# A change to a kernel

A Trainium2 kernel in raw Bass. Each change is traced through the code before it is run; then its result is given, and at the end why.

## The inputs

From the reference program:

~~~python
D_MODEL = 1024
BATCH = 1
SEQ = 512
DEPTH = 2
DEC_BATCH = 8
DEC_SEQ = 4
PAST_LEN = 4096
PAGE_SIZE = 128
MIX_WIDTH = D_MODEL
H_GLA = 4
DV_GLA = (MIX_WIDTH // 2) // H_GLA
DK_GLA = DV_GLA // 2
GATE_RANK = 16
GATE_TEMP = 16.0
H_RET = 4
DK_RET = (MIX_WIDTH // 2) // H_RET
DV_RET = DK_RET
D_FF = ((8 * D_MODEL // 3 + 127) // 128) * 128
CHUNK = 64
ROPE_BASE = 10000.0
EPS = 1e-6
PROJ_SIZES = (H_GLA * DK_GLA, H_GLA * DK_GLA, H_GLA * DV_GLA, H_GLA * DV_GLA, GATE_RANK,
              H_RET * DK_RET, H_RET * DK_RET, H_RET * DV_RET, H_RET * DV_RET)
PROJ_COLS = sum(PROJ_SIZES)
kernel_name = "hymba_gla_retnet_macaron_step"
_drawn_inputs = setup_inputs
def setup_inputs(seed: int = 0) -> dict:
    key = jax.random.key(seed)
    ks = jax.random.split(key, 16)
    f = jnp.float32
    nrm = lambda k, shape, s: jax.random.normal(k, shape, f) * s
    return {
        "x_prompt": nrm(ks[0], (BATCH, SEQ, D_MODEL), 1.0),
        "x_sample": nrm(ks[1], (DEC_BATCH, DEC_SEQ, D_MODEL), 1.0),
        "state_gla": nrm(ks[2], (DEPTH, DEC_BATCH, H_GLA, DK_GLA, DV_GLA), 2.0),
        "state_ret": nrm(ks[3], (DEPTH, DEC_BATCH, H_RET, DK_RET, DV_RET), 2.0),
        "norm_g": 1.0 + nrm(ks[4], (DEPTH, 6, D_MODEL), 0.05),
        "w1_gu": nrm(ks[5], (DEPTH, D_MODEL, 2 * D_FF), D_MODEL ** -0.5),
        "w1_down": nrm(ks[6], (DEPTH, D_FF, D_MODEL), D_FF ** -0.5),
        "w2_gu": nrm(ks[7], (DEPTH, D_MODEL, 2 * D_FF), D_MODEL ** -0.5),
        "w2_down": nrm(ks[8], (DEPTH, D_FF, D_MODEL), D_FF ** -0.5),
        "w_in": nrm(ks[9], (DEPTH, D_MODEL, PROJ_COLS), D_MODEL ** -0.5),
        "w_a2": nrm(ks[10], (DEPTH, GATE_RANK, H_GLA * DK_GLA), GATE_RANK ** -0.5),
        "b_a": nrm(ks[11], (DEPTH, H_GLA * DK_GLA), 0.1),
        "gn_gla": 1.0 + nrm(ks[12], (DEPTH, H_GLA * DV_GLA), 0.05),
        "gn_ret": 1.0 + nrm(ks[13], (DEPTH, H_RET * DV_RET), 0.05),
        "w_out": nrm(ks[14], (DEPTH, MIX_WIDTH, D_MODEL), MIX_WIDTH ** -0.5),
    }
def setup_inputs(seed=0):
    import zlib
    import numpy as np
    out = dict(_drawn_inputs(seed))
    spreads = {}
    factors = {}
    for name, (base, spread) in spreads.items():
        noise = np.random.default_rng([zlib.crc32(name.encode()), seed]).standard_normal(out[name].shape)
        drawn = base * np.exp(spread * noise) if base else spread * noise
        out[name] = __import__('jax').numpy.asarray(drawn.astype(out[name].dtype))
    for name, factor in factors.items():
        out[name] = (out[name] * factor).astype(out[name].dtype)
    return out
~~~

## The kernel

This version passes the check below. Parts that the changes do not touch are left out, as marked.

~~~python
from contextlib import ExitStack
import concourse.bass as bass
from concourse import mybir
F32 = mybir.dt.float32
F32R = mybir.dt.float32r
U8 = mybir.dt.uint8
ALU = mybir.AluOpType
ACT = mybir.ActivationFunctionType
AX = mybir.AxisListType
P = 128
EPS = 1e-6
LN_EXP = "natural_log_exp_and_others"
GATE_TEMP = 16.0
SPLIT_SLOTS = 4
UNITS = 4
UNIT_KT = 8
# ... lines 17 to 21 left out
        self.sem, self.per = sem, per_layer
# ... lines 23 to 32 left out
def trunk_kernel(nc, x_prompt, x_sample, state_gla, state_ret, norm_g, w1_gu, w1_down, w2_gu, w2_down,
                 w_in, w_a2, b_a, gn_gla, gn_ret, w_out, consts, masks,
                 y_prompt, y_sample, gla_p, ret_p, gla_s, ret_s, gammas):
    DEPTH, NS, HG, DKG, DV = state_gla.shape
# ... lines 37 to 39 left out
    TS = NS * DS
    T = TP + TS
    HALF = T // 2
    TA = 2 * CH
    TOK = (slice(0, TA), slice(TA, T))
    KD = D // P
    KP = KD // 2
    FF = w1_down.shape[1]
    KF = FF // P
    GR = w_a2.shape[1]
    NCH = TP // CH
    HA = HG + HR
    QT = HG * DKG // P
    NN = norm_g.shape[1]
    DOWN_KT = [(KF + UNITS - 1 - u) // UNITS for u in range(UNITS)]
    FULL_KT = [KD] * UNITS
    HELD_UNITS = (0, 1, 2)
    HELD = sum(DOWN_KT[u] for u in HELD_UNITS)
    cc, _ = const_layout(HR, T, TS, NS)
# ... lines 59 to 69 left out
    IN_GROUPS = (("qk_a", 0), ("q_r", RET_Q), ("k_r", RET_K), ("v_a", GLA_V), ("v_r", RET_V),
                 ("g_a", GLA_G), ("g_r", RET_G))
    NIN = 1 + UNITS * len(IN_GROUPS)
    UP_GROUPS, DOWN_GROUPS, OUT_GROUPS = KF // 2, KD, KD // UNITS
    UP = (0, UP_GROUPS + DOWN_GROUPS + len(IN_GROUPS) + OUT_GROUPS)
    DOWN = (UP[0] + UP_GROUPS, UP[1] + UP_GROUPS)
    WIN = DOWN[0] + DOWN_GROUPS
    WOUT = WIN + len(IN_GROUPS)
    GROUPS = DOWN[1] + DOWN_GROUPS
# ... lines 79 to 88 left out
    ROT0 = 1 + UNITS
    V_LAST = 5 * UNITS
    G0 = V_LAST + 1
    S = NCH
    QUADS = P // TS
    KR, KG = HR * P, QT * P
    IN_ORDER = (1, 2, 3, 0) + tuple(range(4, NIN))
    IN_BANK = [6, 0, 2, 4] + [2 * (t % 2) for t in range(4, NIN)]
# ... lines 97 to 103 stand in the diff
    BACK_S_AT = 6
    DELTAS_BEHIND = {1: (0, 1), 2: (2, 3), 3: (4,), 4: (5, 6), 5: (7,)}
    UPDATE_ORDER = tuple(range(HG, HA)) + tuple(range(HG))
    with ExitStack() as ctx:
# ... lines 108 to 111 left out
        def sig(name, per_layer):
            return Signal(sem(name), per_layer)
        def overlay(*tensors):
            out = []
            with ExitStack() as place:
                for name, shape, dt in tensors:
                    out.append(place.enter_context(nc.sbuf_tensor(name, shape, dt)))
            return out
        x = sb("x", [P, KD, T])
        raw = sb("raw", [P, UNITS, UNIT_KT, P])
        w_hi = sb("w_hi", [P, SPLIT_SLOTS, UNIT_KT // 2, P], F32R)
        w_lo = sb("w_lo", [P, SPLIT_SLOTS, UNIT_KT // 2, P], F32R)
# ... lines 124 to 134 left out
        xs_hi, xs_lo = overlay(("xs_hi", [P, KD, T], F32R), ("xs_lo", [P, KD, T], F32R))
        y, = overlay(("y", [P, KD, T], F32))
        _, held = overlay(("ahead_of_held", [P, KD * T], F32), ("held", [P, HELD, 2, P], F32R))
        ret_state, gla_state, v_gla_s, v_split, k_split = overlay(
# ... lines 139 to 141 left out
        _, v_spread, k_spread = overlay(
# ... lines 143 to 145 left out
        h_hi, h_lo = overlay(("h_hi", [P, KF, T], F32R), ("h_lo", [P, KF, T], F32R))
        x_tok, vec_rows, mask_rows = overlay(("x_tok", [P, NCH + 1, D], F32), ("vec_rows", [P, P], F32),
                                             ("mask_rows", [P, masks.shape[1]], F32))
        y_tok, = overlay(("y_tok", [P, NCH + 1, D], F32))
        (qk_a, b_cum, e_buf, k_lvl, _, q_dec, k_dec, v_t, g_t, q_r, k_r, a_gla, a_gla_s, a_ret_s,
         w_a2_sb) = overlay(
            ("qk_a", [P, 2 * QT, T], F32), ("b_cum", [P, QT, T], F32), ("e_buf", [P, QT, T], F32),
            ("k_lvl", [P, QT, T], F32), ("spare", [P, QT, HALF], F32),
# ... lines 154 to 161 left out
        v_tok, k_tok, a_ret, s_ret, o_tok, rms, v_ret_s = overlay(
# ... lines 163 to 167 left out
        v_rows, = overlay(("v_rows", [P, 2, HA, P], F32R))
        _, y_out, o_lo, o_hi = overlay(("ahead_of_v_t", [P, 7 * QT * T + QT * HALF], F32), ("y_out", [P, KD, T], F32),
                                       ("o_lo", [P, HA, T], F32R), ("o_hi", [P, HA, T], F32R))
        assert KD == HA == 2 * HR
        _, x_sq = overlay(("ahead_of_g_t", [P, (7 * QT + HA) * T + QT * HALF], F32), ("x_sq", [P, KD, T], F32))
# ... lines 173 to 178 stand in the diff
        q_ret_s = v_tok[:, 0].rearrange("p h v -> p (h v)")[:, 0:HR * QW].rearrange("p (h t) -> p h t", t=QW)
        def v_by_batch(i):
            return v_rows[:, (i + 1) % 2].rearrange("p h v -> p (h v)")[:, 0:NS * DV].rearrange("p (b v) -> p b v", b=NS)
        ps = ctx.enter_context(nc.psum_tensor("ps", [P, 8, 512], F32))
# ... lines 183 to 191 left out
        def c(name, parts=P):
            a, b = cc[name]
            return cst[0:parts, a:b]
# ... lines 195 to 203 left out
        raw_ready = [sem(f"raw_ready{i}") for i in range(UNITS)]
# ... lines 205 to 207 left out
        split_used = [sem(f"split_used{i}") for i in range(SPLIT_SLOTS)]
        x_turned = sem("x_turned")
        s_zeroed = sem("s_zeroed")
        w_a2_loaded, a_loaded = sem("w_a2_loaded"), sem("a_loaded")
# ... lines 212 to 218 stand in the diff
        y_sq, y_read = sig("y_sq", 3 * KD + 4), sig("y_read", 3 * KD + 4)
        acc_step = sig("acc_step", 3 * (KD - 2))
        post_sum, post_log, post_ready = sig("post_sum", 3 * 2), sig("post_log", 3 * 2), sig("post_ready", 3 * 2)
        x_ready = sig("x_ready", 3 * 2 * KP)
        y_scaled = sig("y_scaled", 3 * 2 * KP)
        gate_scaled, up_scaled = sig("gate_scaled", 2 * KF), sig("up_scaled", 2 * KF)
        gate_silu, h_prod = sig("gate_silu", 2 * KF), sig("h_prod", 2 * KF)
        hh_ready, h_ready = sig("hh_ready", 2 * KF), sig("h_ready", 2 * KF)
        in_read = sig("in_read", NIN)
        z_ready, z_abs, z_min = sig("z_ready", 1), sig("z_abs", 1), sig("z_min", 1)
        z_exp, z_ln, log_gate, b_ready = sig("z_exp", 1), sig("z_ln", 1), sig("log_gate", 1), sig("b_ready", 1)
        swapped, rot_parts, rotated = sig("swapped", 2 * HR), sig("rot_parts", 2 * HR), sig("rotated", 2 * HR)
        silu_done = sig("silu_done", HA)
        diff_ready, exp_ready, prod_ready = sig("diff_ready", NL + 1), sig("exp_ready", NL + 2), sig("prod_ready", NL + 2)
        diag_prod = sig("diag_prod", 1)
        scores_ready, scores_taken, a_zeroed = sig("scores_ready", NL + 2), sig("scores_taken", NL + 2), sig("a_zeroed", 1)
        NSTEP = NCH + 1
        turned, v_tok_ready, k_tok_ready = sig("turned", NSTEP + 1), sig("v_tok_ready", NCH), sig("k_tok_ready", NCH)
        qd_ready, q_zeroed, q_masked = sig("qd_ready", NCH - 1), sig("q_zeroed", 1), sig("q_masked", 1)
        ret_scores, a_ret_ready = sig("ret_scores", NSTEP), sig("a_ret_ready", NSTEP)
        state_delta, state_ready = sig("state_delta", NCH), sig("state_ready", NCH)
        o_ready, o_sq, o_ms = sig("o_ready", NSTEP), sig("o_sq", NSTEP), sig("o_ms", NSTEP)
        o_log, o_root, o_normed = sig("o_log", NSTEP), sig("o_root", NSTEP), sig("o_normed", NSTEP)
        o_turned, o_gated = sig("o_turned", NSTEP), sig("o_gated", NSTEP - 1)
        first_copied, first_gated = sig("first_copied", 1), sig("first_gated", 1)
        rows_spread = sig("rows_spread", 1)
        k_decayed, k_high, k_low = sig("k_decayed", 1), sig("k_high", 1), sig("k_low", 1)
        v_high, v_low = sig("v_high", 2), sig("v_low", 2)
        v_masked, s_delta, s_updated = sig("v_masked", HA), sig("s_delta", HA), sig("s_updated", HA)
        states_stored, states_loaded = sem("states_stored"), sem("states_loaded")
        oh_ready, ol_ready = sig("oh_ready", 3 * HA), sig("ol_ready", 3 * HA)
# ... lines 250 to 257 left out
        def wait(eng, signal, l, i):
            eng.wait_ge(signal.sem, signal.at(l, i))
        def split_slot(u, half):
            return 2 * (u % 2) + half
        def half_units(kt):
            return (0, 0, (kt + 1) // 2), (1, (kt + 1) // 2, kt // 2)
        UNIT_ORDER = tuple((u, half) for u in range(UNITS) for half in range(2))
        PAIR_ORDER = ((0, 0), (1, 0), (0, 1), (1, 1)) + UNIT_ORDER[4:]
        def wait_unit(eng, g, u):
            eng.wait_ge(split_used[split_slot(u, 1)], 2 * g + (u // 2 + 2))
        def wait_in_tile(eng, l, t):
            wait_unit(eng, l * GROUPS + (WIN + (t - 1) // UNITS), (t - 1) % UNITS)
# ... lines 270 to 274 left out
        STATS_BEHIND = {(l, q): (l, q - 1) if q else (l - 1, 2) for l in range(DEPTH) for q in range(3) if l or q}
        def wait_x(eng, l, q, a, k):
            if l == 0 and q == 0:
# ... lines 278 to 286 stand in the diff
            s = split_slot(u, half)
            return w_hi[:, s, 0:n, :], w_lo[:, s, 0:n, :]
        def ahead_of_wait(eng):
# ... lines 290 to 297 left out
        def _(sp):
# ... lines 299 to 303 left out
            def unit(g, u, rows, kt):
                sp.wait_ge(split_ready[split_slot(u, 1)], 2 * g + (u // 2 + 1))
                sp.sem_inc(units_issued, 1)
                sp.dma_start(raw[:, u, 0:kt, :], rows.rearrange("(k p) m -> p k m", p=P)).then_inc(raw_ready[u], 16)
            def k_parts(g, w, l, cols, kts):
                k0 = 0
                for u in range(UNITS):
                    unit(g, u, w[l, k0 * P:(k0 + kts[u]) * P, cols], kts[u])
                    k0 += kts[u]
            def ffn(l, f, w_gu, w_down):
                with sp.Fori(0, UP_GROUPS) as i:
                    for u in range(UNITS):
                        unit(l * GROUPS + UP[f] + i, u, w_gu[l, :, bass.ds(i * (2 * P) + (u // 2 * P + u % 2 * FF), P)], KD)
                with sp.Fori(0, DOWN_GROUPS) as m:
                    k_parts(l * GROUPS + DOWN[f] + m, w_down, l, bass.ds(m * P, P), DOWN_KT)
            with sp.Fori(0, DEPTH) as l:
                ffn(l, 0, w1_gu, w1_down)
                for j, (_, col) in enumerate(IN_GROUPS):
                    for u in range(UNITS):
                        unit(l * GROUPS + (WIN + j), u, w_in[l, :, col + u * P:col + (u + 1) * P], KD)
                for j in range(OUT_GROUPS):
                    for u in range(UNITS):
                        unit(l * GROUPS + (WOUT + j), u, w_out[l, :, j * (UNITS * P) + u * P:j * (UNITS * P) + (u + 1) * P], KD)
# ... lines 327 to 345 left out
            sp.wait_ge(stored, 4 * 16)
        @block.gpsimd
        def _(pool):
# ... lines 349 to 358 stand in the diff
            def spread_sample(l):
                wait(pool, in_read, l, NIN - 1)
                for n, src, dst in ((HA, v_t, v_spread), (HR, k_r, k_spread[:, 0:HR, :]), (QT, k_dec, k_spread[:, HR:HR + QT, :])):
# ... lines 362 to 364 left out
            def mask_queries(l):
                pool.wait_ge(tables_loaded, 16)
                wait(pool, o_ready, l, NCH - 2)
                pool.sem_inc(mask_begun, 1)
# ... lines 369 to 378 left out
                            src[:, :, t0:t0 + nb * DS].rearrange("p h (b t) -> p h b t", b=nb),
                            scale.broadcast_to([P, n, nb, DS]), ALU.mult)
# ... lines 381 to 387 stand in the diff
                        group(l * GROUPS + DOWN[f] + i, DOWN_KT)
                    group(l * GROUPS + DOWN[f] + KD - 1, DOWN_KT, keep=HELD_UNITS)
                    if f == 0:
# ... lines 391 to 403 stand in the diff
                pe.sem_inc(split_used[s], 1)
            def wait_split(g, u, half):
                pe.wait_ge(split_ready[split_slot(u, half)], 2 * g + (u // 2 + 3))
            def products(wh, wl, hi, lo, kx, bank, start, stop, parts=(0, 1)):
                for n, (w, v) in enumerate(((wh, hi), (wh, lo), (wl, hi))):
                    for a in parts:
                        mm = pe.matmul(bank_part(bank, a), w, v[:, kx, TOK[a]], start=(start and n == 0),
                                       stop=(stop and n == 2))
                return mm
            def unit(g, u, kt, hi, lo, k0, bank, first, last, before_k=None, halves=(0, 1)):
                for half, h0, n in half_units(kt):
                    if half not in halves:
                        continue
                    s = split_slot(u, half)
                    wait_split(g, u, half)
                    for k in range(n):
                        if before_k:
                            before_k(k0 + h0 + k)
                        mm = products(w_hi[:, s, k, :], w_lo[:, s, k, :], hi, lo, k0 + h0 + k, bank, first and h0 + k == 0, last and h0 + k == kt - 1)
                    mm.then_inc(split_used[s], 1)
            def keep_clock_up(n, bank):
                for _ in range(n):
                    pe.matmul(ps[:, bank, 0:2 * P], ones, cst[:, 0:2 * P], start=True, stop=True)
            def pre_stats(l, q):
                wait(pe, xsq_step, l, q * KP + KP - 1)
                for cols, place in STATS_PLACE:
                    mm = pe.matmul(place, ones, x_sq[:, 0, cols], start=True, stop=True)
                mm.then_inc(pre_sum.sem, 1)
            def up_chunk(g, par):
                for j in range(2):
                    unit(g, 2 * par + j, KD, xs_hi, xs_lo, 0, 4 * par + 2 * j, True, True)
            def first_three(l, q, g0):
                for a in range(2):
                    for half, k0, n in half_units(KD):
                        if a == 0:
# ... lines 439 to 444 stand in the diff
                                mm = products(w_hi[:, s, k, :], w_lo[:, s, k, :], xs_hi, xs_lo, k0 + k, 2 * j,
# ... lines 446 to 453 stand in the diff
                        for k in range(n):
                            mm = products(w_third[:, k0 + k, 0, :], w_third[:, k0 + k, 1, :], xs_hi, xs_lo, k0 + k, 4,
                                          k0 + k == 0, k0 + k == KD - 1, parts=(a,))
                        if a == 1:
                            mm.then_inc(split_used[split_slot(2, half)], 1)
            def ffn(l, f):
                g0 = l * GROUPS + UP[f]
                if f == 1:
                    wait(pe, s_updated, l, HA - 1)
# ... lines 463 to 471 stand in the diff
                        up_chunk(g0 + i, par)
                wait(pe, up_scaled, l, f * KF + KF - 2)
                def down_tile(m, par, before_k=None):
                    k0 = 0
                    for u in range(UNITS):
                        unit(l * GROUPS + DOWN[f] + m, u, DOWN_KT[u], h_hi, h_lo, k0, 2 * par, u == 0, u == UNITS - 1,
                             before_k=before_k)
                        k0 += DOWN_KT[u]
                down_tile(0, 0, before_k=lambda k: wait(pe, h_ready, l, f * KF + k))
                down_tile(1, 1)
                with pe.Fori(1, DOWN_GROUPS // 2 - 1) as i:
                    for par in range(2):
                        pe.wait_ge(y_read.sem, l * y_read.per + i * 2 + (Y_AT[2 * f] + par - 1))
                        down_tile(i * 2 + par, par)
                wait(pe, y_read, l, Y_AT[2 * f] + KD - 4)
                down_tile(KD - 2, 0)
                wait(pe, y_read, l, Y_AT[2 * f] + KD - 3)
                last_down_tile(l, f)
            def last_down_tile(l, f):
                g = l * GROUPS + DOWN[f] + KD - 1
                starts = [sum(DOWN_KT[:u]) for u in range(UNITS)]
                for a, order in ((0, (0, 1, 2, 3)), (1, (3, 0, 1, 2))):
                    for u in order:
                        for half, h0, n in half_units(DOWN_KT[u]):
                            s = split_slot(u, half)
                            if a == 0:
                                wait_split(g, u, half)
                            wh, wl = weight_place(u, half, h0, n, u in HELD_UNITS)
                            for k in range(n):
                                kx = starts[u] + h0 + k
                                mm = products(wh[:, k, :], wl[:, k, :], h_hi, h_lo, kx, 2, u == order[0] and h0 + k == 0,
                                              u == order[-1] and h0 + k == DOWN_KT[u] - 1, parts=(a,))
                                if k == n - 1 and a == (0 if u in HELD_UNITS else 1):
                                    mm.then_inc(split_used[s], 1)
                        if a == 1 and u in HELD_UNITS:
                            mm.then_inc(held_used.sem, 1)
                        if a == 1 and u == order[0]:
                            post_stats(l, 2 * f, 0)
                    if a == 0:
# ... lines 511 to 516 stand in the diff
                    pe.matmul(bank_part(4, a), ones, sq[:, (KD - 2) % 2, TOK[a]], start=False, stop=False)
                pe.matmul(bank_part(4, a), ones, sq[:, (KD - 1) % 2, TOK[a]], start=False, stop=True)\
                    .then_inc(post_sum.sem, 1)
            def in_tile(l, t, halves=(0, 1)):
                j, u = (t - 1) // UNITS, (t - 1) % UNITS
                if t >= 4 and 0 in halves:
                    wait(pe, in_read, l, t - 2 if t >= 6 else t - 4)
                unit(l * GROUPS + (WIN + j), u, KD, xs_hi, xs_lo, 0, IN_BANK[t], True, True, halves=halves)
# ... lines 525 to 531 stand in the diff
                            mm = pe.matmul(bank_part(IN_BANK[0], a)[0:2 * GR], a_w[:, k, :], v[:, k, TOK[a]],
                                           start=(k == 0 and n == 0), stop=(k == KD - 1 and n == 1))
                mm.then_inc(a_done.sem, 1)
# ... lines 535 to 542 left out
            def level_scores(l, n):
# ... lines 544 to 557 left out
                if m < DS:
                    wait(pe, scores_taken, l, n - 1)
                    pe.sem_inc(sample_begun, 1)
                    for hh in range(QT):
                        for p in range(2):
                            rows = slice(p * DKG, (p + 1) * DKG)
                            mm = pe.matmul(ps[0:TS, 4 + 2 * ((n + 1) % 2) + p, hh * TS // 2:(hh + 1) * TS // 2],
                                           k_lvl[rows, hh, TP:T], q_lvl[rows, hh, TP // 2:HALF], start=True, stop=True)
                mm.then_inc(scores_ready.sem, 1)
            def diagonal_scores(l, sample):
                wait(pe, diag_prod, l, 0)
                wait(pe, scores_taken, l, NL if sample else NL - 1)
                pe.sem_inc(sample_begun, 1)
# ... lines 571 to 597 left out
            def turn_sample(l, part):
                b0 = BANK0[S]
                if part == 0:
# ... lines 601 to 604 left out
                for h in range(HG):
                    pe.transpose(ps[:, b0 + part, h * P:(h + 1) * P], v_spread[:, part * HG + h, :], ident)
                for i in range(QT if part else HR):
                    mm = pe.transpose(ps[:, b0 + 2 + part, i * P:(i + 1) * P], k_spread[:, part * HR + i, :], ident)
# ... lines 609 to 671 left out
            def out_sample(l, heads):
                if heads[0] == 0:
                    wait(pe, q_masked, l, 0)
                    pe.wait_ge(states_loaded, l * STATE_LOADS + STATE_LOADS)
                    pe.sem_inc(sample_begun, 1)
# ... lines 677 to 737 left out
            def first_out_pair(l):
                g = l * GROUPS + WOUT
                for half, k0, n in half_units(KD):
                    for j in range(2):
                        wait_split(g, j, half)
                    for k in range(n):
                        if k0 + k == BACK_S_AT:
                            back(l, S)
                        wait(pe, ol_ready, l, k0 + k)
                        for j in range(2):
                            s = split_slot(j, half)
                            products(w_hi[:, s, k, :], w_lo[:, s, k, :], o_hi, o_lo, k0 + k, 4 + 2 * j, k0 + k == 0,
                                     k0 + k == KD - 1, parts=(0,))
                for j in range(2):
                    for half, k0, n in half_units(KD):
                        s = split_slot(j, half)
                        for k in range(n):
                            wait(pe, ol_ready, l, 2 * HA + k0 + k)
                            mm = products(w_hi[:, s, k, :], w_lo[:, s, k, :], o_hi, o_lo, k0 + k, 4 + 2 * j, k0 + k == 0,
                                          k0 + k == KD - 1, parts=(1,))
                        mm.then_inc(split_used[s], 1)
            def out_projection(l):
                first_out_pair(l)
                for m in range(1, KD - 2):
                    if m > 1:
                        wait(pe, y_read, l, Y_AT[1] + m - 2)
                        unit(l * GROUPS + (WOUT + m // UNITS), m % UNITS, KD, o_hi, o_lo, 0, 4 + 2 * (m % 2), True, True)
                    for i in DELTAS_BEHIND[m]:
# ... lines 766 to 801 stand in the diff
                mm = pe.transpose(ps[:, 4, d * TS:(d + 1) * TS], x_tok[0:TS, NCH, d * P:(d + 1) * P], ident[0:TS, 0:TS])
            mm.then_inc(x_turned, 1)
            for d in range(KD):
# ... lines 805 to 813 left out
            for l in range(DEPTH):
                ffn(l, 0)
                first_three(l, 1, l * GROUPS + WIN)
                gate_tile(l)
                for t in range(UNITS, NIN - 2):
                    in_tile(l, t)
                    if t == UNITS:
# ... lines 821 to 839 left out
            post_stats(DEPTH - 1, 2, 1)
            for a in range(2):
                if a:
                    wait(pe, post_log, DEPTH - 1, 5)
                else:
                    wait(pe, y_read, DEPTH - 1, Y_AT[2] + KD)
# ... lines 846 to 857 left out
        def _(act):
            def pre_high(l, q, a, k):
                wait_x(act, l, q, a, k)
                act.activation(xs_hi[:, k, TOK[a]], x[:, k, TOK[a]], ACT.Copy, scale=gain(l, 2 * q, k))\
# ... lines 862 to 865 left out
                act.activation(dst, src, ACT.Ln, bias=eps, scale=1.0 / D).then_inc(log_sig.sem, 1)
                wait(act, log_sig, l, i)
                act.activation(dst, dst, ACT.Exp, scale=-0.5).then_inc(ready_sig.sem, 1)
# ... lines 869 to 882 stand in the diff
                    split_high(l * GROUPS + (WIN + (t - 1) // UNITS), (t - 1) % UNITS, FULL_KT)
                else:
                    split_high(l * GROUPS + WOUT, t - NIN, FULL_KT)
            def first_group(l, q):
                return l * GROUPS + (UP[0], WIN, UP[1])[q]
            def pre_norm(l, q, first=0):
                g = first_group(l, q)
                for k in range(first, KD):
                    pre_high(l, q, 0, k)
                    if l == 0 and q == 0 and 1 <= k <= 4:
                        split_high(g, (k - 1) % 2, FULL_KT, ((k - 1) // 2,))
                if l == 0 and q == 0:
                    act.dma_start(cst[:, cc["cos"][0]:], consts[:, cc["cos"][0]:]).then_inc(tables_loaded, 16)
# ... lines 896 to 902 stand in the diff
                        pre_square(l, q, k // 2)
                split_high(g, 3, FULL_KT)
                if q != 1:
                    split_high(g + 1, 0, FULL_KT)
# ... lines 907 to 918 left out
            def up_pair(l, f, i, next_kts, units=((0, 1), (2, 3))):
                for par in range(2):
# ... lines 921 to 925 left out
                    for u in units[par]:
                        split_high(l * GROUPS + UP[f] + i + 1, u, next_kts)
            def up(l, f):
                act.preload_act_table(ACT.Silu)
                up_pair(l, f, 0, FULL_KT, units=((1,), (2, 3)))
                with act.Fori(1, UP_GROUPS - 1) as i:
                    up_pair(l, f, i, FULL_KT)
                up_pair(l, f, UP_GROUPS - 1, DOWN_KT)
            def first_units(l, q, units):
                if q == 2 and l == DEPTH - 1:
                    return
                g = first_group(l + q // 2, (q + 1) % 3)
                for u, half in units:
                    split_high(g, u, FULL_KT, (half,))
            def split_before(l, q, g0, m):
                if q != 1:
# ... lines 942 to 957 stand in the diff
                    wait(act, acc_step, l, q * (KD - 2) + max(m - 2, 1) - 1)
                act.activation(sq[:, m % 2, cols], tile, ACT.Square).then_inc(y_sq.sem, 1)
                act.activation(y_buf(q)[:, m, cols], tile, ACT.Copy, scale=post_gain(l, q, m))\
                    .then_inc(y_read.sem, 1)
            def post_norm(l, q, g0, last_unit, after_tile=None):
# ... lines 963 to 967 left out
                for m in range(KD - 1 if q != 1 else KD - 2):
                    split_before(l, q, g0, m)
                    wait_unit(act, *last_unit(g0, m))
                    evict(l, q, m)
                    split_behind(l, q, g0, m)
                    if after_tile:
                        after_tile(l, m)
                if q == 1:
                    first_units(l, q, UNIT_ORDER[0:2])
# ... lines 977 to 994 stand in the diff
                evict(l, q, KD - 1, TOK[0])
                first_units(l, q, UNIT_ORDER[2:4])
# ... lines 997 to 1005 left out
            down_unit = lambda g0, m: (g0 + m, UNITS - 1)
            out_unit = lambda g0, m: (g0 + m // UNITS, m % UNITS)
# ... lines 1008 to 1048 left out
            def take_sample(l, part):
                wait(act, turned, l, S + part)
                bank = ps[:, BANK0[S] + part, :].rearrange("p (h v) -> p h v", v=DV)
                act.activation((v_gla_s, v_ret_s)[part][:, :, :], bank[0:TS], ACT.Copy)
                act.activation(v_split[:, HG * part:HG * part + HG, :], bank, ACT.Copy).then_inc(v_high.sem, 1)
# ... lines 1054 to 1065 left out
            def high_outputs(l, part):
                if part == 0:
                    wait(act, first_gated, l, 0)
                wait(act, o_gated, l, (0, NCH - 2, S - 1)[part])
                for h in range(HA):
                    act.activation(o_hi[:, h, CONV[part]], v_t[:, h, CONV[part]], ACT.Copy, scale=head_gain(l, h))\
                        .then_inc(oh_ready.sem, 1)
            def store_behind(l, m):
                for i in DELTAS_BEHIND.get(m - 1, ()):
# ... lines 1075 to 1099 left out
            for l in range(DEPTH):
                pre_norm(l, 0, 4 if l else 0)
                up(l, 0)
                post_norm(l, 0, l * GROUPS + DOWN[0], down_unit)
                pre_norm(l, 1, 4)
                for t in range(UNITS + 1, SCAN_SLOT + 2):
# ... lines 1106 to 1115 left out
                for t in range(SCAN_SLOT, NIN):
# ... lines 1117 to 1139 left out
                    if t in IN_SLOT_STEPS:
                        kind, c_ = IN_SLOT_STEPS[t]
                        for part in HALF_STEPS.get(kind, (kind,)):
                            act_step(l, part, c_)
# ... lines 1144 to 1159 left out
                post_norm(l, 1, l * GROUPS + WOUT, out_unit, after_tile=store_behind)
                pre_norm(l, 2, AHEAD_OF_6)
                up(l, 1)
                post_norm(l, 2, l * GROUPS + DOWN[1], down_unit)
# ... lines 1164 to 1172 left out
        def _(dve):
            def pre_low(l, q, a, k):
                wait(dve, xh_ready, l, (2 * q + a) * KD + k)
                dve.scalar_tensor_tensor(out=xs_lo[:, k, TOK[a]], in0=x[:, k, TOK[a]], scalar=gain(l, 2 * q, k),
                                         in1=xs_hi[:, k, TOK[a]].bitcast(F32), op0=ALU.mult, op1=ALU.subtract)\
                   .then_inc(xs_ready.sem, 1)
            def add_x_squares(l, q):
                for n, (to, frm, size, ready, step) in enumerate(((0, 2, 2, 1, None), (4, 6, 2, 3, None), (0, 4, 2, None, 1),
                                                                  (0, 1, 1, None, 2))):
                    if ready is not None:
                        wait(dve, xsq_ready, l, q * KP + ready)
                    if step is not None:
# ... lines 1185 to 1187 left out
            def up(l, f):
                with dve.Fori(0, UP_GROUPS) as i:
                    for par in range(2):
                        at = l * gate_scaled.per + i * 2 + (f * KF + par + 1)
                        wait(dve, pre_ready, l, 2 * f)
                        wait_unit(dve, l * GROUPS + UP[f] + i, 2 * par + 1)
# ... lines 1194 to 1205 left out
            def add_squares(l, q, m):
                if m == 0 or m == KD - 1:
                    return
                wait(dve, y_sq, l, Y_AT[q] + m)
# ... lines 1210 to 1214 left out
            def residual(l, q, pre=None):
# ... lines 1216 to 1218 left out
                for a in range(2):
# ... lines 1220 to 1229 left out
                    for j in (0, 2):
# ... lines 1231 to 1234 left out
                        if pre is not None:
# ... lines 1236 to 1239 left out
                if pre is not None:
                    add_x_squares(*pre)
            def take_tile(l, t):
# ... lines 1243 to 1250 left out
                kind, i = IN_GROUPS[(t - 1) // UNITS][0], (t - 1) % UNITS
                out = {"qk_a": qk_a, "v_a": v_t, "q_r": q_r, "k_r": k_r, "v_r": v_t, "g_a": g_t, "g_r": g_t}[kind]
                i += {"v_r": HG, "g_r": HG}.get(kind, 0)
# ... lines 1254 to 1284 left out
            def products(l, s):
                queries, keys = qk_a[:, 0:QT, :], qk_a[:, QT:2 * QT, :]
                j = STEPS.index(s)
                wait(dve, exp_ready, l, j)
                if s == "q":
                    dve.tensor_copy(chunk_decay[:, :, 0:NCH], e_buf[:, :, CH - 1:TP:CH])
                    dve.tensor_copy(chunk_decay[:, :, NCH:NCH + NS], e_buf[:, :, TP + DS - 1:T:DS])
                    dve.tensor_tensor(q_dec[:, :, :], queries, e_buf[:, :, :], ALU.mult).then_inc(prod_ready.sem, 1)
                elif s == "k":
                    dve.tensor_tensor(k_dec[:, :, :], keys, e_buf[:, :, :], ALU.mult).then_inc(prod_ready.sem, 1)
                else:
                    m = LEVELS[s]
                    w = T if m < DS else TP
                    if s:
                        wait(dve, scores_ready, l, s - 1)
                    else:
                        wait(dve, a_zeroed, l, 0)
                    dve.tensor_tensor(k_lvl[:, :, 0:w], keys[:, :, 0:w], e_buf[:, :, 0:w], ALU.mult)
                    dve.tensor_tensor(q_lvl[:, :, 0:w // 2].rearrange("p q (n m) -> p q n m", m=m),
                                      by_block(queries, w, m)[:, :, :, 1, :],
                                      by_block(e_buf, w, m)[:, :, :, 1, :], ALU.mult).then_inc(prod_ready.sem, 1)
# ... lines 1306 to 1346 left out
            def low_values(l, part):
                wait(dve, v_high, l, part)
                low, heads = slice(P // 2, P), slice(HG * part, HG * part + HG)
                dve.tensor_tensor(v_split[low, heads, :], ps[low, BANK0[S] + part, :].rearrange("p (h v) -> p h v", v=DV),
# ... lines 1351 to 1433 left out
            def low_outputs(l, part):
                for h in range(HA):
                    wait(dve, oh_ready, l, part * HA + h)
                    dve.scalar_tensor_tensor(out=o_lo[:, h, CONV[part]], in0=v_t[:, h, CONV[part]], scalar=head_gain(l, h),
                                             in1=o_hi[:, h, CONV[part]].bitcast(F32), op0=ALU.mult, op1=ALU.subtract)\
# ... lines 1439 to 1498 left out
            for l in range(DEPTH):
# ... lines 1500 to 1503 left out
                for t in IN_ORDER:
# ... lines 1505 to 1516 left out
                    if t == UNITS:
# ... lines 1518 to 1535 left out
                    if t in PROD_SLOT:
                        products(l, PROD_SLOT[t])
# ... lines 1538 to 1543 left out
                    if t in IN_SLOT_STEPS:
                        kind, c_ = IN_SLOT_STEPS[t]
                        for part in HALF_STEPS.get(kind, (kind,)):
# ... lines 1547 to 1597 left out
def _tables(np, HR, DKR, TP, NS, DS):
    TS = NS * DS
    T = TP + TS
    cols, n = const_layout(HR, T, TS, NS)
    tab = np.zeros((P, n), np.float32)
    def put(name, a):
        lo, hi = cols[name]
# ... lines 1605 to 1607 left out
    half = DKR // 2
# ... lines 1609 to 1624 left out
    keep = np.ones((P, T))
# ... lines 1626 to 1630 left out
    parts = []
# ... lines 1632 to 1634 left out
    parts.append(np.eye(CH, dtype=bool))
    return tab, np.concatenate(parts, 1).astype(np.float32), [float(g) for g in gam]
def kernel(**inputs):
# ... lines 1638 to 1644 left out
    DEPTH, NS, HG, DKG, DV = given["state_gla"].shape
# ... lines 1646 to 1659 left out
~~~

## The check

Each version is built for the chip and then run in the instruction-level simulator with its race detector on. The run must end, and the outputs must be finite and agree with the reference within bounds. A version can fail by a data race, a semaphore race, a deadlock, NaN or inf, wrong values, a read of memory that it has not written, or a refusal by the build. The simulator fills memory that was never written with NaN and refuses most reads of bytes that still belong to an earlier tile.

## Change 1, to the kernel above

~~~diff
--- before.py
+++ after.py
@@ -97,7 +97,8 @@
     IN_SLOT_STEPS = {23: ("turn", 0), 24: ("scores", 0), 25: ("out", 0), 26: ("turn", 1)}
     HALF_STEPS = {"out": ("squares", "root"), "scores": ("scores", "state")}
     TURN_BANKS = (7, 4, 5)
-    WARM_UP, AHEAD_OF_6 = 7, 2
+    WARM_UP, AHEAD_OF_6 = 7, 4
+    STATS_AT, SUMS_AT = (2, 2, 2), 3
     assert NCH == 4
     BANK0 = (4, 4, 0, 4, 0)
     BACK_BANKS = ((2, 3), (5, 7), (1, 3), (5, 7), (1, 3))
@@ -173,6 +174,8 @@
         _, q_lvl = overlay(("ahead_of_g_t2", [P, (7 * QT + HA) * T + QT * HALF], F32), ("q_lvl", [P, QT, HALF], F32))
         _, w_third = overlay(("ahead_of_a_gla", [P, (7 * QT + 2 * HA + 2 * HR) * T + QT * HALF], F32),
                              ("w_third", [P, UNIT_KT, 2, P], F32R))
+        _, w_fourth = overlay(("ahead_of_fourth", [P, 7 * QT * T + QT * HALF - 2 * UNIT_KT * P], F32),
+                              ("w_fourth", [P, UNIT_KT, 2, P], F32R))
         sb("h_place", [P, 2 * KF * T])
         QW = NS * TS
         q_gla_s = acc[:, 0:QT * QW].rearrange("p (q t) -> p q t", t=QW)
@@ -212,7 +215,7 @@
         a_high, a_split, a_done = sig("a_high", 1), sig("a_split", 1), sig("a_done", 1)
         xh_ready, xs_ready = sig("xh_ready", 3 * 2 * KD), sig("xs_ready", 3 * 2 * KD)
         xsq_ready, xsq_step, pre_sum = sig("xsq_ready", 3 * KP), sig("xsq_step", 3 * KP), sig("pre_sum", 3)
-        out_part_done = sig("out_part_done", 3)
+        out_part_done = sig("out_part_done", 4)
         part_done, held_used = sig("part_done", 2), sig("held_used", 2 * len(HELD_UNITS))
         pre_log, pre_ready = sig("pre_log", 3), sig("pre_ready", 3)
         Y_AT = (0, KD + 1, 2 * KD + 3)
@@ -278,9 +281,10 @@
                 eng.wait_ge(x_ready.sem, k + 2)
             else:
                 eng.wait_ge(x_ready.sem, X0 + (l * 3 + q - 1) * 2 * KP + a * KP + k // 2 + 1)
-        def weight_place(u, half, k0, n, keep, third=False):
-            if third:
-                return w_third[:, k0:k0 + n, 0, :], w_third[:, k0:k0 + n, 1, :]
+        THIRD_OWN, LAST_OWN = {2: w_third}, {2: w_third, 3: w_fourth}
+        def weight_place(u, half, k0, n, keep, own=None):
+            if own is not None:
+                return own[:, k0:k0 + n, 0, :], own[:, k0:k0 + n, 1, :]
             if keep:
                 at = sum(DOWN_KT[:u]) + k0
                 return held[:, at:at + n, 0, :], held[:, at:at + n, 1, :]
@@ -349,10 +353,10 @@
             for s in range(SPLIT_SLOTS):
                 pool.sem_inc(split_ready[s], 2)
             pool.wait_ge(loaded, LOADS)
-            def group(g, kts, order=UNIT_ORDER, keep=(), first=False):
+            def group(g, kts, order=UNIT_ORDER, keep=(), own={}):
                 for i, (u, half) in enumerate(order):
                     _, k0, n = half_units(kts[u])[half]
-                    hi, lo = weight_place(u, half, k0, n, u in keep, first and u == 2)
+                    hi, lo = weight_place(u, half, k0, n, u in keep, own.get(u))
                     pool.wait_ge(hi_split, g * (2 * UNITS) + (i + 1))
                     pool.tensor_tensor(lo, raw[:, u, k0:k0 + n, :], hi.bitcast(F32), ALU.subtract)\
                         .then_inc(split_ready[split_slot(u, half)], 1)
@@ -381,7 +385,7 @@
                 o.then_inc(q_masked.sem, 1)
             for l in range(DEPTH):
                 for f in range(2):
-                    group(l * GROUPS + UP[f], FULL_KT, UNIT_ORDER if l or f else PAIR_ORDER, first=True)
+                    group(l * GROUPS + UP[f], FULL_KT, UNIT_ORDER if l or f else PAIR_ORDER, own=THIRD_OWN)
                     with pool.Fori(1, UP_GROUPS) as i:
                         group(l * GROUPS + UP[f] + i, FULL_KT)
                     with pool.Fori(0, DOWN_GROUPS - 1) as i:
@@ -391,13 +395,13 @@
                         wait(pool, a_high, l, 0)
                         pool.tensor_tensor(a_w[:, :, GR:2 * GR], a_raw[:, :, :], a_w[:, :, 0:GR].bitcast(F32),
                                            ALU.subtract).then_inc(a_split.sem, 1)
-                        group(l * GROUPS + WIN, FULL_KT, first=True)
+                        group(l * GROUPS + WIN, FULL_KT, own=THIRD_OWN)
                         with pool.Fori(1, len(IN_GROUPS)) as i:
                             group(l * GROUPS + WIN + i, FULL_KT)
                         spread_sample(l)
                         mask_queries(l)
                         group(l * GROUPS + WOUT, FULL_KT)
-                        group(l * GROUPS + WOUT + 1, FULL_KT, first=True)
+                        group(l * GROUPS + WOUT + 1, FULL_KT, own=LAST_OWN)
         @block.tensor
         def _(pe):
             for s in range(SPLIT_SLOTS):
@@ -439,6 +443,8 @@
                             for j in range(2):
                                 wait_split(g0, j, half)
                         for k in range(n):
+                            if a == 0 and k0 + k == STATS_AT[q] and (l, q) in STATS_BEHIND:
+                                post_stats(*STATS_BEHIND[l, q], 1)
                             wait(pe, xs_ready, l, (q * 2 + a) * KD + k0 + k)
                             for j in range(2):
                                 s = split_slot(j, half)
@@ -446,8 +452,6 @@
                                               k0 + k == 0, k0 + k == KD - 1, parts=(a,))
                                 if a == 1 and k == n - 1:
                                     mm.then_inc(split_used[s], 1)
-                            if a == 0 and k0 + k == (3 if q == 2 else 1) and (l, q) in STATS_BEHIND:
-                                post_stats(*STATS_BEHIND[l, q], 1)
                     for half, k0, n in half_units(KD):
                         if a == 0:
                             wait_split(g0, 2, half)
@@ -463,9 +467,8 @@
                 elif l == 0:
                     keep_clock_up(WARM_UP, 6)
                 first_three(l, 2 * f, g0)
-                unit(g0, 3, KD, xs_hi, xs_lo, 0, 6, True, True, halves=(0,))
-                pre_stats(l, 2 * f)
-                unit(g0, 3, KD, xs_hi, xs_lo, 0, 6, True, True, halves=(1,))
+                unit(g0, 3, KD, xs_hi, xs_lo, 0, 6, True, True,
+                     before_k=lambda k: pre_stats(l, 2 * f) if k == SUMS_AT else None)
                 with pe.Fori(1, UP_GROUPS) as i:
                     for par in range(2):
                         pe.wait_ge(up_scaled.sem, l * up_scaled.per + i * 2 + (f * KF + par - 1))
@@ -511,6 +514,8 @@
                         mm.then_inc(part_done.sem, 1)
             def post_stats(l, q, a):
                 wait(pe, acc_step, l, q * (KD - 2) + KD - 3)
+                if q == 1 and a == 1:
+                    wait(pe, y_read, l, Y_AT[q] + KD + 1)
                 pe.matmul(bank_part(4, a), ones, acc[:, TOK[a]], start=True, stop=False)
                 wait(pe, y_sq, l, Y_AT[q] + KD - 1 + (a if q != 1 else 2 * a))
                 if q == 1 and a == 1:
@@ -525,7 +530,7 @@
             def gate_tile(l):
                 wait(pe, a_split, l, 0)
                 for k in range(KD):
-                    if k == KD // 2:
+                    if k == SUMS_AT:
                         pre_stats(l, 1)
                     for n, v in enumerate((xs_hi, xs_lo)):
                         for a in range(2):
@@ -766,36 +771,34 @@
                         sample_delta(l, i)
                 last_out_tiles(l)
             def last_out_tiles(l):
-                g, u6, u7 = l * GROUPS + (WOUT + OUT_GROUPS - 1), UNITS - 2, UNITS - 1
-                for half in range(2):
-                    pe.sem_inc(split_used[split_slot(u6, half)], 1)
-                def part_6(a):
-                    for half, k0, n in half_units(KD):
-                        if a == 0:
-                            wait_split(g, u6, half)
-                        for k in range(k0, k0 + n):
-                            mm = products(w_third[:, k, 0, :], w_third[:, k, 1, :], o_hi, o_lo, k, 4, k == 0, k == KD - 1,
-                                          parts=(a,))
-                    mm.then_inc(out_part_done.sem, 1)
+                g = l * GROUPS + (WOUT + OUT_GROUPS - 1)
+                def slots_free(u):
+                    for half in range(2):
+                        pe.sem_inc(split_used[split_slot(u, half)], 1)
+                def part(u, a, half):
+                    _, k0, n = half_units(KD)[half]
+                    if a == 0:
+                        wait_split(g, u, half)
+                    w = LAST_OWN[u]
+                    for k in range(k0, k0 + n):
+                        mm = products(w[:, k, 0, :], w[:, k, 1, :], o_hi, o_lo, k, 4 + 2 * (u % 2), k == 0, k == KD - 1,
+                                      parts=(a,))
+                    if half == 1:
+                        mm.then_inc(out_part_done.sem, 1)
                 wait(pe, y_read, l, Y_AT[1] + KD - 4)
-                part_6(0)
+                slots_free(2)
+                part(2, 0, 0)
+                part(2, 0, 1)
                 wait(pe, y_read, l, Y_AT[1] + KD - 3)
-                for a in range(2):
-                    for half, k0, n in half_units(KD):
-                        s = split_slot(u7, half)
-                        if a == 0:
-                            wait_split(g, u7, half)
-                        for k in range(n):
-                            mm = products(w_hi[:, s, k, :], w_lo[:, s, k, :], o_hi, o_lo, k0 + k, 6, k0 + k == 0,
-                                          k0 + k == KD - 1, parts=(a,))
-                        if a == 1:
-                            mm.then_inc(split_used[s], 1)
-                            if half == 0:
-                                wait(pe, y_read, l, Y_AT[1] + KD - 2)
-                                post_stats(l, 1, 0)
-                    if a == 0:
-                        mm.then_inc(out_part_done.sem, 1)
-                part_6(1)
+                slots_free(3)
+                part(3, 0, 0)
+                part(3, 0, 1)
+                part(3, 1, 0)
+                wait(pe, y_read, l, Y_AT[1] + KD - 2)
+                post_stats(l, 1, 0)
+                part(3, 1, 1)
+                part(2, 1, 0)
+                part(2, 1, 1)
             pe.wait_ge(loaded, LOADS)
             pe.transpose(ps[:, 5, 0:NV], vec_rows[0:NV, :], ident[0:NV, 0:NV]).then_inc(vec_turned, 1)
             for d in range(KD):
@@ -869,14 +872,14 @@
             def post_root(l, q, a):
                 wait(act, post_sum, l, 2 * q + a)
                 root(acc[:, TOK[a]], bank_part(4, a), 2 * q + a, post_log, post_ready, l)
-            def split_high(g, u, kts, halves_of=(0, 1), keep=False, third=False):
+            def split_high(g, u, kts, halves_of=(0, 1), keep=False, own=None):
                 for half in halves_of:
                     if half == 0:
                         act.wait_ge(raw_ready[u], g * 16 + 16)
                     _, k0, n = half_units(kts[u])[half]
-                    if not keep and not third:
+                    if not keep and own is None:
                         act.wait_ge(split_used[split_slot(u, half)], 2 * g + (u // 2 + 1))
-                    hi, _ = weight_place(u, half, k0, n, keep, third)
+                    hi, _ = weight_place(u, half, k0, n, keep, own)
                     act.activation(hi, raw[:, u, k0:k0 + n, :], ACT.Copy).then_inc(hi_split, 1)
             def split_in(l, t):
                 if t < NIN:
@@ -896,7 +899,8 @@
                     act.dma_start(mask_rows[:, :], masks).then_inc(masks_loaded, 16)
                 if (l, q) in STATS_BEHIND:
                     post_root(*STATS_BEHIND[l, q], 1)
-                split_high(g, 2, FULL_KT, third=True)
+                if q != 2:
+                    split_high(g, 2, FULL_KT, own=w_third)
                 for k in range(KD):
                     pre_high(l, q, 1, k)
                     if k % 2:
@@ -942,16 +946,16 @@
                     split_high(g0 + m + 1, 0, DOWN_KT, keep=(m + 2 == KD))
                     split_high(g0 + m + 1, 1, DOWN_KT, (0,), keep=(m + 2 == KD))
                 elif m + 2 == KD - 1:
-                    split_high(g0 + (m + 2) // UNITS, (m + 2) % UNITS, FULL_KT, (0,))
+                    split_high(g0 + (m + 2) // UNITS, (m + 2) % UNITS, FULL_KT, (0,), own=w_fourth)
             def split_behind(l, q, g0, m):
                 if q != 1:
                     split_high(g0 + m + 1, 1, DOWN_KT, (1,), keep=(m + 2 == KD))
                     split_high(g0 + m + 1, 2, DOWN_KT, keep=(m + 2 == KD))
                     split_high(g0 + m + 1, 3, DOWN_KT)
                 elif m + 2 < KD - 1:
-                    split_high(g0 + (m + 2) // UNITS, (m + 2) % UNITS, FULL_KT, third=(m + 2 == KD - 2))
+                    split_high(g0 + (m + 2) // UNITS, (m + 2) % UNITS, FULL_KT, own=w_third if m + 2 == KD - 2 else None)
                 elif m + 2 < KD:
-                    split_high(g0 + (m + 2) // UNITS, (m + 2) % UNITS, FULL_KT, (1,))
+                    split_high(g0 + (m + 2) // UNITS, (m + 2) % UNITS, FULL_KT, (1,), own=w_fourth)
             def evict(l, q, m, cols=slice(0, T)):
                 tile = pair((2 if q == 1 else 0) + m % 2)[:, cols]
                 if m >= 2:
@@ -977,18 +981,18 @@
                     wait(act, out_part_done, l, 0)
                     evict(l, q, KD - 2, TOK[0])
                     after_tile(l, KD - 2)
+                    first_units(l, q, UNIT_ORDER[2:4])
                     wait(act, out_part_done, l, 1)
                     evict(l, q, KD - 1, TOK[0])
                     post_root(l, q, 0)
-                    first_units(l, q, UNIT_ORDER[2:3])
-                    wait_unit(act, *last_unit(g0, KD - 1))
+                    wait(act, out_part_done, l, 2)
                     evict(l, q, KD - 1, TOK[1])
-                    first_units(l, q, UNIT_ORDER[3:4])
                     act.wait_ge(states_stored, l * STATE_DMAS + STATE_DMAS)
                     for k in range(AHEAD_OF_6):
                         pre_high(l, 2, 0, k)
-                    wait(act, out_part_done, l, 2)
+                    wait(act, out_part_done, l, 3)
                     evict(l, q, KD - 2, TOK[1])
+                    split_high(first_group(l, 2), 2, FULL_KT, own=w_third)
                     return
                 first_units(l, q, UNIT_ORDER[0:2])
                 wait(act, part_done, l, q // 2)
~~~

### Trace

**Step 1, the hunks.**
1. `AHEAD_OF_6` goes 2 to 4; new `STATS_AT`, `SUMS_AT`.
2. New overlay `w_fourth` in the `h_place` area.
3. `out_part_done` has 4 increments per layer.
4. `weight_place` takes `own`; `THIRD_OWN`, `LAST_OWN`.
5. Pool `group` passes `own`; the last out group uses both tensors.
6. `first_three`: `post_stats(...,1)` moves before `xs_ready` of k=2.
7. `ffn`: `pre_stats` moves inside unit 3, before k=3; `gate_tile` likewise.
8. `post_stats`: new `y_read` wait for q=1, a=1.
9. `last_out_tiles`: rewritten order and slot releases.
10. ScalarE: `split_high` with `own`; unit 7 goes to `w_fourth`; the tail of `post_norm` is reordered; unit 2 of the second FFN is split there.

**Step 2, where `w_fourth` lies.** D=1024 gives KD=8; T=544, HALF=272, QT=2, HA=8, HR=4, KF=22. The start is 7·2·544 + 2·272 − 2048 = 6112 floats, and the size is 8·2·128 = 2048, so the end is 8160. That equals `ahead_of_v_t`, so `y_out` at 8160, `o_lo` at 12512, `o_hi` at 16864 and `w_third` at 21216..23264 are untouched. `h_place` has 23936 floats, so nothing grows. In the first overlay `qk_a` ends at 2176, `b_cum` 3264, `e_buf` 4352, `k_lvl` 5440, spare 5984, `q_dec` 7072, `k_dec` 8160. The new buffer therefore covers nearly all of `q_dec` and all of `k_dec`.

**Step 3, are `q_dec` and `k_dec` dead by then?** The first write is ScalarE's `split_high(..., (0,), own=w_fourth)` in `split_before` at m=5. ScalarE has by then passed `wait_unit` for m=4, the completion of out tile 4 on TensorE. Matmuls complete in program order per the Trainium skill's TensorE page, so the scan's matmuls and transposes are finished. GpSimd's `mask_queries` sits behind `q_masked`, which `out_sample` waits for. `spread_sample` reads `k_dec` for `k_spread`, which `turn_sample` transposes; its wait lines are left out. The `v_tok` overlay sizes are left out too, but `v_tok`'s scan uses precede the out tiles. No printed live reader remains. Later, `h_hi` overwrites 6112 onward only after second-FFN products, behind the last tiles in TensorE order.

**Step 4, split order.** GpSimd consumes `hi_split` in order g·8+i+1. For the last out group ScalarE gives unit 6 both halves after m=4, unit 7 half 0 before tile 5's eviction and half 1 behind it. Then `first_units` gives next-group unit 0, then `UNIT_ORDER[2:4]`, which is unit 1 both halves; the end of `post_norm` gives unit 2; `pre_norm` skips it for q=2 and gives unit 3. GpSimd's order is the same 0,1,2,3, with unit 2 in `w_third` under `THIRD_OWN` and the out group's unit 3 in `w_fourth` under `LAST_OWN`. Writers and readers name the same tensors.

**Step 5, `split_used` counts.** Each slot starts at 1 and gains two per group. Could an early `pe.sem_inc` stand in for an unfinished matmul? Slots 0,1: `slots_free(2)` now follows `wait(pe, y_read, l, Y_AT[1] + KD - 4)`, tile 4 evicted, so ScalarE's wait for that unit, 2g+2, was already met by the matmul's own increment. Slots 2,3: `slots_free(3)` follows the wait on `KD - 3`, tile 5 evicted, whose `wait_unit` on slot 3 had also passed. The sequencer increment therefore overtakes nothing it could impersonate. Next-group units 0 and 1 require 2(g+1)+1, which needs both increments. The physical slots were last read by tiles 4 and 5, complete by then.

**Step 6, progress through the tail.** ScalarE: evict 5, split unit 7 half 1, split next unit 0 (slots freed after `y_read` 4), wait part 0. TensorE: `part(2,0,*)` raises `out_part_done` to 1; after `y_read` 5 it frees slots 2,3 and runs `part(3,0,*)`, raising 2. ScalarE evicts tile 6 a=0, splits unit 1, evicts tile 7 a=0. TensorE meanwhile runs `part(3,1,0)`, waits `y_read` index 6, then `post_stats(l,1,0)` waits y_sq index 7, which tile 7 a=0 supplies. `post_root` follows. `part(3,1,1)` gives 3 and `part(2,1,1)` gives 4, without further waits. The indices 0..3 match the four increments. No cycle.

**Step 7, PSUM.** Parts use banks 4/5 for tile 6 and 6/7 for tile 7, as `bank_part` with `pair` implies. Tile 4 left 4/5 before `part(2,...)`, tile 5 left 6/7 before `part(3,...)`. `post_stats(...,0)` starts a group in bank 4 after `y_read` 6, while the interrupted tile 7 group is in bank 7. Its `first_mm` clears nothing live. `part(2,1,*)` in bank 5 runs beside ScalarE's root on bank 4, a different bank.

**Step 8, moved `post_stats(...,1)`.** For q=2 the first matmul overwrites bank 5, holding tile 6 a=1. The old place came after `xs_ready` k=3; the new place needs `wait(pe, y_read, l, Y_AT[q] + KD + 1)`: index 9, the tenth increment, exactly evict(6, a=1). The Square read of that bank precedes the copy on ScalarE's FIFO. For q=0 and 1 the place between k=1 and k=2 is the same as before.

**Step 9, four ahead.** Before evicting tile 6 a=1, ScalarE runs `pre_high` k=0..3, needing x pairs 0 and 1 of a=0. These rest on `post_ready` of a=0 and VectorE; most of residual's body is left out. TensorE needs only k=0,1 before `post_stats`. `xs_hi` shares space with the states; `act.wait_ge(states_stored, ...)` stands before, and TensorE's deltas (issued by m=5) ended before `out_part_done` 3. `pre_norm(l, 2, AHEAD_OF_6)` resumes at 4, so no `xh_ready` is doubled.

**Step 10, earlier unit 2 split.** `w_third` was last read by `part(2,1,1)`; the split follows `wait(act, out_part_done, l, 3)`. Did the old split also guard bank 5 from unit 2's a=1 products until the root had read it? It did, and now does not. However, those products follow a=1 `xs_ready` waits, whose `pre_high` comes after `post_root(...,1)` in ScalarE order. Bank 4 for a=0 was read by `post_root(l,1,0)` before the split. `x_sq` overlaps `o_lo`, but `pre_square` runs only in the a=1 loop, after that root.

**Step 11, `pre_stats` at k=3.** It already interrupted an open group at k=4; `STATS_PLACE` is left out, but a clearing of the group's bank would not depend on k. It waits for `xsq_step`, made by ScalarE and VectorE without unit 3 or the gate tile. No cycle arises.

**Step 12, weighing.** No fault was found. The riskiest access is `w_fourth` over `q_dec`/`k_dec`, closed by ScalarE's `wait_unit` for tile 4 before m=5; next is the bank 5 overwrite, closed by the new `y_read` wait. Left-out lines in the residual and spread are the remaining doubt. The forecast is that this version passes.

Verdict before the run: it passes the check (chance of passing: 87 in 100).

### Result

The version passed the check. It also gave the right result on a Trainium2 chip.

## Why change 1 passed

A near version failed with a data race:

~~~text
PsumBankConflict: PSUM bank conflict (core 0): Activation READ(ps) and the earlier PE WRITE(ps) both use PSUM bank 5, partitions 0-31, and nothing orders them: the earlier instruction is PE instruction #5439 and engine Activation is only synchronized with PE instructions through #5426.
Prior Instruction I-5210 :  PE Matmult wait:S[acc_step]>=12 out=[dt.float32@ps_set+2560:[[4096, 128], [1, 288]]] in=[dt.float32@acc_set+256:[[544, 128], [1, 288]], dt.float32@cst_set+128:[[3057, 128], [1, 128]]] start_tensor_calc=True stop_tensor_calc=False tile_size=(128, 128) tile_position=(0, 0) 
[cut]
~~~

From that version to this one:

~~~diff
--- before.py
+++ after.py
@@ -515,4 +515,6 @@
             def post_stats(l, q, a):
                 wait(pe, acc_step, l, q * (KD - 2) + KD - 3)
+                if q == 1 and a == 1:
+                    wait(pe, y_read, l, Y_AT[q] + KD + 1)
                 pe.matmul(bank_part(4, a), ones, acc[:, TOK[a]], start=True, stop=False)
                 wait(pe, y_sq, l, Y_AT[q] + KD - 1 + (a if q != 1 else 2 * a))
~~~

The easiest place to break was bank 5 at `post_stats(l, 1, 1)`. Its first matmul, `bank_part(4, a)` with `start=True`, overwrites tile 6's second part, which ScalarE still has to evict. The `y_sq` wait stands only after that matmul.

In the passing kernel before the change, `post_stats` ran behind the `xs_ready` wait of k=3. With `AHEAD_OF_6 = 2`, `pre_high` for k=2 and k=3 followed `evict(l, q, KD - 2, TOK[1])` on ScalarE, so that wait ordered the read first. Now four `pre_high` calls precede the eviction and `STATS_AT` is 2, so no `xs_ready` wait covers it.

The added `wait(pe, y_read, l, Y_AT[q] + KD + 1)` does. Evictions count six whole tiles, then tile 6 part 0, tile 7 part 0, tile 7 part 1, tile 6 part 1: relative index 9 is the last.

The near version lacks only those two lines. Its message names a PE write at `ps_set+2560`, which is 5·512, waiting `S[acc_step]>=12` (6+5+1) and reading 288 columns of `acc`, against an unordered Activation read. The rule is in the message and in the Trainium skill's PSUM page: two engines on one bank and quadrant need ordering, since accesses at the same time raise a collision error. The near version's chip run: not run.

The trace in hindsight. The forecast was right. Step 8 decided it: index 9 is the tenth increment, and it belongs to the eviction of tile 6's second part, the very pair the near version's message reports. Step 10 also closed the remaining bank 5 exposure, unit 2's second-part products, through `post_root` standing before the `pre_high` calls of a=1.

Recounted and confirmed: 6112 to 8160 for `w_fourth`, 21216 for `w_third`, and four `out_part_done` increments.

Steps 3, 9 and 11 leaned on left-out lines: the waits before the transposes of the spread keys, the residual body and `STATS_PLACE`. The pass settles those doubts for the simulator, and the right result on the chip agrees.

To carry over. When more work is moved ahead of a PSUM eviction on ScalarE, or a matmul into that bank is moved earlier, check whether the matmul's old data wait was the only thing ordering it behind the eviction, and count the new wait's index against the eviction order.
